# A change to a kernel

A Trainium2 kernel in raw Bass. Each change is traced through the code before it is run; then its result is given, and at the end why.

## The inputs

From the reference program:

~~~python
D_MODEL = 1024
BATCH = 1
SEQ = 256
DEPTH = 2
GRID_W = 64
CTX_LEN = 256
HEAD_DIM = 64
BLK = 128
WINDOW = 128
ROPE_THETA = 10000.0
EPS = 1e-6
NEG = -1e30
N_HEADS_A = 8
N_KV_A = 2
GROUP_A = N_HEADS_A // N_KV_A
N_HEADS_B = 8
N_KV_B = 2
GROUP_B = N_HEADS_B // N_KV_B
QA_W = N_HEADS_A * HEAD_DIM
KVA_W = N_KV_A * HEAD_DIM
QB_W = N_HEADS_B * HEAD_DIM
KVB_W = N_KV_B * HEAD_DIM
IN_AB = QA_W + 2 * KVA_W + QB_W + 2 * KVB_W
AB_SPLITS = (QA_W, QA_W + KVA_W, QA_W + 2 * KVA_W, QA_W + 2 * KVA_W + QB_W, QA_W + 2 * KVA_W + QB_W + KVB_W)
MIX_AB = QA_W + QB_W
N_HEADS_C = 8
DV_C = 2 * HEAD_DIM
IN_C = 3 * N_HEADS_C * DV_C
MIX_C = N_HEADS_C * DV_C
N_GROUPS = 4
EXPERTS_PER_GROUP = 8
N_EXPERTS = N_GROUPS * EXPERTS_PER_GROUP
TOP_K = 2
D_EXPERT = 512
N_EVEN = (DEPTH + 1) // 2
N_ODD = DEPTH // 2
NSA_HEADS = 8
NSA_KV_GROUPS = 2
NSA_HEAD_DIM = 64
NSA_BRANCHES = 3
CMP_BLOCK = 32
CMP_STRIDE = 16
CMP_HIDDEN = 256
SEL_BLOCK = 64
N_SELECT = 16
N_LOCAL = 2
MLA_HEADS = 8
def setup_inputs(seed=0):
    out = dict(first_inputs(seed))
    for name, value in second_inputs(seed + 1).items():
        if name != "x":
            out[name + "_2"] = value
    return out
def setup_inputs(seed=0):
    import zlib
    import numpy as np
    out = dict(_drawn_inputs(seed))
    spreads = {}
    factors = {'norm_mix': 3.235,
     'qn_a': 8.0,
     'kn_a': 8.0,
     'sink_a': 8.0,
     'qn_b': 8.0,
     'kn_b': 8.0,
     'qn_c': 6.568,
     'kn_c': 6.87,
     'lam_c': 2.722,
     'b_group': 5.61,
     'b_expert': 8.0,
     'cmp_pos_k_2': 7.8,
     'mla_q_norm_2': 8.0,
     'mla_kv_norm_2': 3.194,
     'nsa_out_norm_2': 4.353,
     'mla_out_norm_2': 4.192,
     'mlp_norm_2': 2.843}
    for name, (base, spread) in spreads.items():
        noise = np.random.default_rng([zlib.crc32(name.encode()), seed]).standard_normal(out[name].shape)
        drawn = base * np.exp(spread * noise) if base else spread * noise
        out[name] = __import__('jax').numpy.asarray(drawn.astype(out[name].dtype))
    for name, factor in factors.items():
        out[name] = (out[name] * factor).astype(out[name].dtype)
    return out
~~~

## The kernel

This version passes the check below. Parts that the changes do not touch are left out, as marked.

~~~python
from contextlib import ExitStack, contextmanager
import numpy as np
import concourse.bass as bass
from concourse import mybir
P = 128
D = 1024
KB = D // P
DEPTH = 2
SEQ = 256
CTX = 256
TOK = SEQ + CTX
HD = 64
# ... lines 13 to 20 left out
SCALE = HD ** -0.5
MLA_D = 96
MLA_SCALE = MLA_D ** -0.5
# ... lines 24 to 43 left out
EXPERT_LAPS = [(PAIRS - 1 - n) // 2 for n in LEAD_PAIRS]
# ... lines 45 to 63 left out
    at, out = 0, {}
    for name, width in spec:
# ... lines 66 to 68 left out
def constants():
    c = {}
    part = np.arange(P)
# ... lines 72 to 77 left out
    rows, cols = np.repeat(np.arange(4, dtype=np.float32), 64), np.tile(np.arange(64, dtype=np.float32), 4)
# ... lines 79 to 89 left out
    keep = np.concatenate([(end[None] <= q[t][:, None]) for t in range(2)], 1)
# ... lines 91 to 106 left out
        self.places, self.at, self.count, self.user = EARLY_PLACES, 0, 0, {}
    def resize(self, size):
        self.places, self.at = list(range(size)), 0
    def take(self):
        slot = self.places[self.at % len(self.places)]
        before = self.user.get(slot)
# ... lines 113 to 117 left out
    def __init__(self, sem, unit=1):
        self.sem, self.unit, self.n, self.laps = sem, unit, 0, []
# ... lines 120 to 127 left out
    def next(self, more=1):
        self.n += more
        return self.value()
# ... lines 131 to 142 left out
def build(nc, t):
# ... lines 144 to 148 left out
    with ctx:
        def sb(name, shape, dt=f32):
            return ctx.enter_context(nc.sbuf_tensor(name, shape, dt))
        def sem(name):
            return ctx.enter_context(nc.semaphore(name))
# ... lines 154 to 156 left out
        hT = sb("hT", [P, KB, TOK])
        hX = hT[:, 0:4, :].rearrange("p a (b n) -> p (a b) n", n=SEQ)
        gate = sb("gate", [P, 2, 2, D])
        rows = sb("rows", [P, 4, D])
        arena = sb("arena", [P, 18432])
        psum = ctx.enter_context(nc.psum_tensor("psum", [P, 8, 512], f32))
        def pa(name, at=0, width=None):
            o, w = par_at[name]
            return par[:, o + at:o + at + (width or w - at)]
        def co(name, at=0, width=None):
            o, w = con_at[name]
            return con[:, o + at:o + at + (width or w - at)]
# ... lines 169 to 187 left out
        sumsq = sb("sumsq", [P, 3, 8])
# ... lines 189 to 191 left out
        nbias, psums, esink, rden, mx = (sb(n, [P, 4, 8]) for n in ("nbias", "psums", "esink", "rden", "mx"))
# ... lines 193 to 198 left out
        probs = arena[:, 12288:14336].rearrange("p (b n) -> p b n", b=2)
        probsT = arena[:, 14336:16384].rearrange("p (b n) -> p b n", b=2)
# ... lines 201 to 207 left out
        oA = rows
# ... lines 209 to 251 left out
        PR = arena[:, 0:2 * IN2].rearrange("p (t n) -> p t n", t=2)
# ... lines 253 to 258 left out
        vBD = arena[:, 9152:9664].rearrange("p (h n) -> p h n", h=8)
# ... lines 260 to 272 left out
        gs = spare[:, 3392:3440].rearrange("p (t n) -> p t n", t=2)
# ... lines 274 to 280 left out
        G_ATTN, G_Q, G_KV, G_MIX, G_MLP = 0, 16, 20, 22, 38
# ... lines 282 to 299 left out
        params_in, consts_in, x_in, out_done = (sem(n) for n in ("params_in", "consts_in", "x_in", "out_done"))
        first_in = sem("first_in")
        zeroed = sem("zeroed")
        loaded = [sem(f"loaded{i}") for i in range(23)]
        used = sem("used")
        mm_v, v_free = sem("mm_v"), sem("v_free")
        mm_a, a_free = sem("mm_a"), sem("a_free")
        v_step, a_step, p_step = sem("v_step"), sem("a_step"), sem("p_step")
        c_ready, mod_row = sem("c_ready"), sem("mod_row")
        x_tile = sem("x_tile")
        x_ready, ss_ready, rs_done, xn_ready, gain_ready = (sem(n) for n in ("x_ready", "ss_ready", "rs_done", "xn_ready", "gain_ready"))
        hs_ready, hs_done, rows_ready = sem("hs_ready"), sem("hs_done"), sem("rows_ready")
        att_s, att_m, att_e, att_t, att_tv, att_ta, att_pv, att_o = (
            sem(n) for n in ("att_s", "att_m", "att_e", "att_t", "att_tv", "att_ta", "att_pv", "att_o"))
        ab_scored, ab_biased, ab_exp, ab_inverse, ab_spread, ab_copied, ab_turned, ab_tv, ab_ta, ab_pv, ab_out = (
            sem("ab_" + n) for n in ("scored", "biased", "exp", "inverse", "spread", "copied", "turned", "tv", "ta", "pv", "out"))
        c_scored, c_biased, c_exp, c_mixed, c_turned, c_ta, c_pv, c_out = (
            sem("c_" + n) for n in ("scored", "biased", "exp", "mixed", "turned", "ta", "pv", "out"))
# ... lines 318 to 323 stand in the diff
        x_fetched = [sem(f"x_fetched{b}") for b in range(2)]
        c_normed, c_squared, c_rooted, c_last = (sem("c_" + n) for n in ("normed", "squared", "rooted", "last"))
        value_product, value_sum, value_copied, value_made = (sem("value_" + n) for n in ("product", "sum", "copied", "made"))
        hrow_ready = sem("hrow_ready")
        x_half, route_ready, columns_stored, columns_in = sem("x_half"), sem("route_ready"), sem("columns_stored"), sem("columns_in")
        gate_columns, gate_turned, gate_taken, gate_stored = (
            sem("gate_" + n) for n in ("columns", "turned", "taken", "stored"))
        gate_in = [sem(f"gate_in{w}") for w in range(2)]
        kv_turned = sem("kv_turned")
        half_in, half_ready, half_used, relu_done, sums_ready = (sem(n) for n in ("half_in", "half_ready", "half_used", "relu_done", "sums_ready"))
        o_turned, o_taken, mix_ready, mix_done = (sem(n) for n in ("o_turned", "o_taken", "mix_ready", "mix_done"))
        rounds_ready = sem("rounds_ready")
        late = [{n: sem(f"late_{n}{l}") for n in ("loaded", "free", "product", "v", "a", "step", "round", "added")} for l in range(2)]
# ... lines 337 to 346 left out
        def steps_ab():
            out = []
            for tile in (2, 3, 0, 1):
                nk = 512 if tile >= 2 else 256
                wide = 512 // nk
                for kind in range(2):
                    for j in range(4 // wide):
                        out.append(dict(tile=tile, nk=nk, wide=wide, kind=kind, pair=j * wide, kv=2 * kind + j * wide // 2,
                                        first=j == 0, last=j == 4 // wide - 1, unit=len(out), head=2 * j * wide))
# ... lines 356 to 361 left out
        AB_WIDE = sum(g["nk"] == 512 for g in AB_STEPS)
        ADDS = [[(2, 0), (3, 0), (2, 1), (3, 1), (0, 0), (1, 0), (0, 1), (1, 1)], [(0, 0), (1, 0), (0, 1), (1, 1)]]
        C_STEPS = [(tile, h) for tile in range(2) for h in range(8)]
        def groups_2():
            out = []
            for m in (0, 1):
                nk = P * (m + 1)
                def half(x, h):
                    return x[64 * (h % 2):64 * (h % 2) + 64]
                q = [half(qT2, h)[:, h // 2, P * m:P * m + P] for h in range(8)]
# ... lines 372 to 378 stand in the diff
                        hs = list(range(h0, h0 + 1024 // nk))[:8]
                        g = dict(nk=nk, heads=hs, mask=(P * m, co("causal")), sink=None, dv=HD)
                        if kind != "mla":
                            hs = hs[0::2] + hs[1::2]
                            g.update(heads=hs, parted=True)
                        if kind == "mla":
                            g.update(scale=MLA_SCALE, out=oA[:, m, 512 + HD * h0:512 + HD * (hs[-1] + 1)],
                                     scores=[(qM[0:MLA_D, h, P * m:P * m + P], kM[0:MLA_D, h, 0:nk]) for h in hs],
# ... lines 387 to 395 stand in the diff
              dict(norm=[(0, 2, 1), (4, 4, 2)], v=(128, 128, 0), q=(256, 2, 4), k=(0, 0)),
              dict(norm=[(0, 4, 2), (4, 2, 3)], v=(384, 128, 128), q=(0, 2, 6), k=(256, 2))]
        def turn_bank(l, j):
            return 4 if j == 3 else 2 * ((11 * l + 9 + j // 2) % 2) + j % 2
        def score_at(g, u):
            half = len(g["heads"]) // 2
            return 512 * (u // half) + g["nk"] * (u % half) if g.get("parted") else g["nk"] * u
        def width(g):
            return g["nk"] * len(g["heads"])
# ... lines 405 to 408 left out
        def _(pool):
# ... lines 410 to 415 left out
            ss, hs, step = Tally(ss_ready), Tally(hs_ready), Tally(p_step)
# ... lines 417 to 421 left out
            def rsqrt_rows(nt):
                pool.wait_ge(ss_ready, ss.next())
                rsqrt(rstd[:, 0, 0:nt], sumsq[:, 0, 0:nt], D).then_inc(rs_done, 1)
            def rsqrt_half(r):
                pool.wait_ge(ss_ready, ss.next())
                rsqrt(rstd[:, 0, 2 * r:2 * r + 2], sumsq[:, 0, 2 * r:2 * r + 2], D).then_inc(rs_done, 1)
            def rsqrt_heads(jobs, n, width=8):
                for j in range(jobs):
                    pool.wait_ge(hs_ready, hs.next())
                    b = 1 + (hs.n - 1) % 2
                    rsqrt(rstd[:, b, 0:width], sumsq[:, b, 0:width], n).then_inc(hs_done, 1)
# ... lines 433 to 436 left out
            def mixes(l):
                for m in range(2):
                    pool.wait_ge(mix_ready, 2 * l + m + 1)
# ... lines 440 to 445 stand in the diff
                pool.wait_ge(c_out, 4 * q + 4)
                squares = blank[:, 0:512].rearrange("p (h n) -> p h n", h=4)
# ... lines 448 to 492 left out
            rsqrt_heads(2 * 2 + 2 * 4, HD)
# ... lines 494 to 498 left out
            for l in range(DEPTH):
                rsqrt_rows(2)
# ... lines 501 to 506 stand in the diff
                pool.wait_ge(ss_ready, ss.next())
                rsqrt(rstd[:, 0, m:m + 1], sumsq[:, 0, m:m + 1], D).then_inc(rs_done, 1)
        @block.scalar
        def _(act):
# ... lines 511 to 518 left out
            def so_far(sem):
                return own.setdefault(sem.name, Tally(sem)).next()
# ... lines 521 to 565 left out
            def norm(n, which, tiles):
                act.wait_ge(gain_ready, n + 1)
                for r in (1, 0)[2 - len(tiles) // 2:]:
                    cols = slice(SEQ * (len(tiles) // 2 - 1 - r), SEQ * (len(tiles) // 2 - r))
                    for k in (2, 6):
# ... lines 571 to 573 left out
                        for j in range(2):
                            inst = act.activation(dst[:, k + j, cols], bank[:, SEQ * j:SEQ * j + SEQ], ACT.Identity,
                                                  bias=modT[n // 2][:, 24 * which + k + j, r:r + 1], scale=gain[:, which, k + j, r:r + 1])
                        inst.then_inc(a_free, 1)
                        act.wait_ge(a_free, so_far(a_free))
            def norm2(g):
                for m in range(2):
                    act.wait_ge(mm_a, jobs.next())
                    bank = next_bank()
                    for j in range(4):
                        inst = act.activation(hT[:, 4 + j, P * m:P * m + P], bank[:, P * j:P * j + P], ACT.Copy, scale=g2[:, g + 4 + j:g + 5 + j])
# ... lines 585 to 596 stand in the diff
                    act.wait_ge(mm_a, jobs.next())
                    bank = next_bank()
                    for b in range(3):
                        g = G_Q + 2 * l + b if b < 2 else G_KV + l
                        inst = act.activation(cqT[:, b, P * m:P * m + P], bank[:, P * b:P * b + P], ACT.Copy, scale=g2[:, g:g + 1])
                    inst.then_inc(a_free, 1)
                def query_T(m):
                    act.wait_ge(mm_a, jobs.next())
                    act.activation(qT2[:, :, P * m:P * m + P], next_bank().rearrange("p (h n) -> p h n", h=4), ACT.Copy).then_inc(a_free, 1)
                def up_T(dst, m):
                    for j in range(2):
                        act.wait_ge(mm_a, jobs.next())
                        bank = next_bank()
                        act.activation(dst[0:MLA_D, 4 * j:4 * j + 4, P * m:P * m + P],
                                       bank[0:MLA_D, :].rearrange("p (h n) -> p h n", h=4), ACT.Copy).then_inc(a_free, 1)
                def keys_T(which, m):
                    act.wait_ge(mm_a, jobs.next())
                    act.activation(kSD[:, which, :, P * m:P * m + P], next_bank()[:, 0:256].rearrange("p (g n) -> p g n", g=2), ACT.Copy).then_inc(a_free, 1)
# ... lines 615 to 666 left out
            def heads_c():
                for c in range(4):
                    for tile in range(4) if c >= 2 else (2, 3):
# ... lines 670 to 673 left out
                        if c < 2:
                            cols = slice(P * (tile - 2), P * (tile - 2) + P)
                            act.activation(qC[:, 4 * c:4 * c + 4, cols], bank, ACT.Copy).then_inc(a_free, 1)
                            act.wait_ge(a_free, so_far(a_free))
                        else:
                            act.activation(kT[:, 4 * c - 8:4 * c - 4, P * tile:P * tile + P], bank, ACT.Copy).then_inc(a_free, 1)
                            act.wait_ge(a_free, so_far(a_free))
            def values_c():
# ... lines 682 to 688 stand in the diff
                    s = psum[:, 2 * (b % 2):2 * (b % 2) + 2, :].rearrange("p a n -> p (a n)")
                    if g["sink"] is not None:
                        act.activation(esink[:, b, 0:heads], mx[:, b, 0:heads], ACT.Exp)
                    for u in range(heads):
                        at = score_at(g, u)
                        inst = act.activation(probs[:, b % 2, nk * u:nk * u + nk], s[:, at:at + nk], ACT.Exp,
                                              bias=nbias[:, b, u:u + 1], scale=g["scale"], accum_out=psums[:, b, u:u + 1])
# ... lines 696 to 701 stand in the diff
                        act.activation(probsT[:, (turned.n - 1) % 2, 512:1024], psum[:, 5, :], ACT.Copy).then_inc(att_ta, 1)
                        act.wait_ge(att_ta, so_far(att_ta))
# ... lines 704 to 711 stand in the diff
                    act.wait_ge(ab_biased, n + 1)
                    nk, heads = g["nk"], 2 * g["wide"]
                    s = flat(2 * (n % 2))
                    if not g["kind"]:
                        act.activation(esink[:, b, 0:heads], mx[:, b, 0:heads], ACT.Exp)
                    for u in range(heads):
                        inst = act.activation(probs_ab[b][:, nk * u:nk * u + nk], s[:, nk * u:nk * u + nk], ACT.Exp,
                                              bias=nbias[:, b, u:u + 1], accum_out=psums[:, b, u:u + 1])
                    inst.then_inc(ab_exp, 1)
                def evac(n):
                    if AB_STEPS[n]["nk"] == 512:
                        act.wait_ge(ab_turned, n + 1)
                        act.activation(probsT[:, n % 2, 512:1024], psum[:, 5, :], ACT.Copy).then_inc(ab_ta, 1)
# ... lines 725 to 741 left out
            def attention_c():
                def exps(n):
                    b = n % 4
                    act.wait_ge(c_biased, n + 1)
                    for u in range(2):
                        inst = act.activation(probs_c[b][:, 512 * u:512 * u + 512], psum[:, 2 * (n % 2) + u, :], ACT.Exp,
                                              bias=nbias[:, b, u:u + 1], accum_out=psums[:, b, u:u + 1])
                    inst.then_inc(c_exp, 1)
# ... lines 750 to 768 left out
            def outputs_T(nt, gains=None):
                for k in range(1, KB, 2):
                    act.wait_ge(mm_a, jobs.next())
                    bank = next_bank()
                    scale = 1.0 if gains is None else gains[:, 0:1]
# ... lines 774 to 906 left out
            chunks.n += 4
            moe(1)
# ... lines 909 to 915 stand in the diff
                mlp()
                chunks.n += 32
            final_squares()
        @block.vector
        def _(dve):
            jobs, chunks = Tally(mm_v), Tally(used)
            heads_done, norms_done = Tally(hs_done), Tally(rs_done)
            scored, expd, turned, valued = Tally(att_s), Tally(att_e), Tally(att_t), Tally(att_pv)
# ... lines 924 to 926 left out
            def so_far(sem):
                return own.setdefault(sem.name, Tally(sem)).next()
# ... lines 929 to 943 left out
                dve.tensor_scalar(nsink[:, :], pa("sink"), -1.0, None, ALU.mult)
# ... lines 945 to 1050 left out
            def heads_ab():
                for j in range(12):
# ... lines 1053 to 1063 left out
                    keep = None
                    if b["v"]:
                        s0, w, d0 = b["v"]
                        keep = (vA[:, tile, d0:d0 + w], s0)
# ... lines 1068 to 1135 left out
            def attention(l, groups):
                def maxima(g):
                    dve.wait_ge(att_s, scored.next())
                    b, nk, heads = (scored.n - 1) % 4, g["nk"], len(g["heads"])
# ... lines 1140 to 1146 left out
                    if g["mask"]:
                        at, m = g["mask"]
                        w = m.shape[-1]
                        if g.get("parted"):
                            part = s[:, :, :, at:at + w]
                            m = m[:, None, None, :].to_broadcast([P, 2, heads // 2, w])
                        else:
                            part = s[:, :, at:at + w]
                            m = m[:, None, :].to_broadcast([P, heads, w])
                        dve.tensor_tensor(part, part, m, ALU.add).then_inc(v_step, 1)
# ... lines 1157 to 1159 left out
                    if g["sink"] is None:
                        dve.tensor_scalar(nbias[:, b, 0:heads], mx[:, b, 0:heads], -g["scale"], None, ALU.mult).then_inc(att_m, 1)
                        dve.wait_ge(att_m, so_far(att_m))
                    else:
                        h = g["sink"]
                        dve.scalar_tensor_tensor(nbias[:, b, 0:heads], mx[:, b, 0:heads], -g["scale"], nsink[:, h:h + heads], ALU.mult, ALU.min).then_inc(v_step, 1)
# ... lines 1166 to 1168 left out
                def evac(g):
                    dve.wait_ge(att_t, turned.next())
# ... lines 1171 to 1223 stand in the diff
                    dve.wait_ge(ab_scored, n + 1)
                    nk, heads = g["nk"], 2 * g["wide"]
                    s = flat(2 * (n % 2)).rearrange("p (u n) -> p u n", u=heads)
                    if g["kind"]:
                        dve.tensor_reduce(nbias[:, b, 0:heads], s, AX, ALU.max, negate=True).then_inc(ab_biased, 1)
                        return
                    if g["tile"] >= 2:
                        at = P if g["tile"] == 2 else 0
                        part = s[:, :, CTX + at:CTX + at + P]
                        m = co("window", at=SEQ * (g["tile"] - 2) + at, width=P)
                        dve.tensor_tensor(part, part, m[:, None, :].to_broadcast([P, heads, P]), ALU.add).then_inc(v_step, 1)
                        dve.wait_ge(v_step, so_far(v_step))
                    dve.tensor_reduce(mx[:, b, 0:heads], s, AX, ALU.max, negate=True).then_inc(v_step, 1)
                    dve.wait_ge(v_step, so_far(v_step))
                    sink = nsink[:, g["head"]:g["head"] + heads].rearrange("p (t s) -> p s t", s=2)
                    top, bias = (x[:, b, 0:heads].rearrange("p (s t) -> p s t", s=2) for x in (mx, nbias))
                    dve.tensor_tensor(bias, top, sink, ALU.min).then_inc(v_step, 1)
                    dve.wait_ge(v_step, so_far(v_step))
                    dve.tensor_tensor(top, bias, sink, ALU.subtract).then_inc(ab_biased, 1)
                def inverse(n):
# ... lines 1244 to 1246 left out
                    den = psums[:, b, 0:heads]
# ... lines 1248 to 1259 left out
                def finish(g):
                    dve.wait_ge(ab_copied, g["unit"] + 1)
                    dve.wait_ge(ab_pv, g["unit"] + 1)
                    cols = slice(P * g["tile"], P * g["tile"] + P)
                    dve.tensor_tensor(hT[:, 4 * g["kind"]:4 * g["kind"] + 4, cols], psum[:, 6, :].rearrange("p (k n) -> p k n", k=4),
                                      inv_rows.rearrange("p (k n) -> p k n", k=4), ALU.mult).then_inc(ab_out, 1)
# ... lines 1266 to 1278 left out
            def attention_c():
                def maxima(n):
                    dve.wait_ge(c_scored, n + 1)
                    s = flat(2 * (n % 2)).rearrange("p (u n) -> p u n", u=2)
                    dve.tensor_reduce(nbias[:, n % 4, 0:2], s, AX, ALU.max, negate=True).then_inc(c_biased, 1)
# ... lines 1284 to 1293 left out
                last = len(C_STEPS)
# ... lines 1295 to 1517 left out
            def moe(l):
# ... lines 1519 to 1653 left out
                add_pair(ADDS[l], last=True)
                dve.memset(mark[:, 0:1], 0.0).then_inc(x_ready, 1)
                dve.wait_ge(x_ready, so_far(x_ready))
            def scaled_T(dst, bank, g):
                return dve.tensor_tensor(dst, bank.rearrange("p (k n) -> p k n", k=4), g2[:, g:g + 4, None].to_broadcast([P, 4, P]), ALU.mult)
            def row_T(m, g):
                dve.wait_ge(mm_v, jobs.next())
                scaled_T(hT[:, 0:4, P * m:P * m + P], next_bank(), g).then_inc(v_free, 1)
# ... lines 1662 to 1668 stand in the diff
                dve.wait_ge(mix_done, 2 * l + 2)
                for h in range(2):
# ... lines 1671 to 1695 left out
            def project2(l):
# ... lines 1697 to 1717 left out
                def latent(m):
                    kept(m, LATENT)
                    q, kv, kr = (PR[:, m, at:at + n] for at, n in ((CQ2, 256), (CKV2, P), (KR2, 32)))
# ... lines 1721 to 1735 left out
                def query_up(m):
# ... lines 1737 to 1743 left out
                    part = q.rearrange("p (h n) -> p h n", h=8)[:, :, HD:MLA_D]
# ... lines 1745 to 1753 left out
                def kv_up(m):
                    k = k_rows[m].rearrange("p (h n) -> p h n", h=8)
                    for j in range(2):
                        kv = taken(m and j, 1).rearrange("p (h n) -> p h n", h=4)
# ... lines 1758 to 1794 left out
            def compress():
# ... lines 1796 to 1804 left out
                dve.wait_ge(v_free, so_far(v_free))
                dve.wait_ge(mm_v, jobs.next())
# ... lines 1807 to 1814 stand in the diff
                    inst.then_inc(v_step, 1)
                    dve.wait_ge(v_step, so_far(v_step))
# ... lines 1817 to 1940 left out
        def _(pe):
# ... lines 1942 to 1946 left out
            expd, tv, ta = Tally(att_e), Tally(att_tv), Tally(att_ta)
# ... lines 1948 to 2038 left out
            def raw_T(m, c):
# ... lines 2040 to 2043 left out
                def turn():
                    pe.wait_ge(*((x_tile, 9 + m) if c else (x_half, m + 1)))
                    pe.wait_ge(free, need)
                    for k in range(4):
                        inst = transpose(bank[:, P * k:P * k + P], X[:, 2 + m, 512 * c + P * k:512 * c + P * k + P])
                    inst.then_inc(mm_v if c else mm_a, 1)
                return turn
            def columns512(w, m, last, tokens=hT, meanwhile=None):
                turn = raw_T(*meanwhile) if meanwhile else None
# ... lines 2053 to 2061 left out
            def value_products():
# ... lines 2063 to 2071 left out
                def first(p, banks):
# ... lines 2073 to 2099 left out
            def heads(blocks, tiles_of, turn, modulate=False, context_behind=None, behind=None):
# ... lines 2101 to 2126 left out
                if behind:
                    first, rest = behind()
# ... lines 2129 to 2161 left out
                    inst = transpose(bank[:, P * j:P * j + P], R[b][:, P * j:P * j + P])
                inst.then_inc(mm_a, 1)
# ... lines 2164 to 2174 stand in the diff
                    if h:
                        pe.wait_ge(o_taken, 4 * l + 4)
                    for m in range(2):
                        for c in range(2):
                            pe.wait_ge(v_free, v_done.value(back=3))
                            bank = v_bank()
                            for i in range(4):
                                inst = pe.matmul(bank, hT[:, 4 * h + i, P * m:P * m + P], w[c][:, i, :], start=i == 0, stop=i == 3)
                            inst.then_inc(used if m else mm_v, 1)
# ... lines 2184 to 2189 stand in the diff
                pe.wait_ge(a_free, a_done.value())
                base = att_n[0]
                att_n[0] += len(groups)
                def scores(n):
                    g = groups[n]
                    if base + n >= 2:
                        pe.wait_ge(att_e, base + n - 1)
                    s = psum[:, 2 * ((base + n) % 2):2 * ((base + n) % 2) + 2, :].rearrange("p a n -> p (a n)")
                    order = range(len(g["scores"]))
                    if g.get("parted"):
                        order = [u for pair in zip(order[:len(order) // 2], order[len(order) // 2:]) for u in pair]
                    for u in order:
                        q, k = g["scores"][u]
                        at = score_at(g, u)
# ... lines 2204 to 2210 stand in the diff
                    p = probs[:, (base + n) % 2, :]
                    for b in range(width(groups[n]) // P):
                        inst = transpose(psum[:, 4 + b // 4, P * (b % 4):P * (b % 4) + P], p[:, P * b:P * b + P])
                    inst.then_inc(att_t, 1)
                def values(n):
# ... lines 2216 to 2243 stand in the diff
                pe.wait_ge(a_free, a_done.value())
                def half(x, s):
                    return x[64 * s:64 * s + 64]
                def scores(n):
                    g = AB_STEPS[n]
                    nk, cols = g["nk"], slice(P * g["tile"], P * g["tile"] + P)
                    if n >= 2:
                        pe.wait_ge(ab_exp, n - 1)
                    for t in range(g["wide"]):
                        for s in range(2):
                            inst = pe.matmul(psum[:, 2 * (n % 2) + s, nk * t:nk * t + nk], half(qT, s)[:, 4 * g["kind"] + g["pair"] + t, cols],
                                             half(kD, s)[:, g["kv"], 0:nk], start=True, stop=True)
                    inst.then_inc(ab_scored, 1)
# ... lines 2257 to 2269 left out
                def turn(n):
                    pe.wait_ge(ab_exp, n + 1)
                    if n:
                        evacuated(n)
                    p = probs_ab[n % 4]
                    for b in range(8):
                        inst = transpose(psum[:, 4 + b // 4, P * (b % 4):P * (b % 4) + P], p[:, P * b:P * b + P])
                    inst.then_inc(ab_turned, 1)
                def values(n):
# ... lines 2279 to 2283 left out
                    pT = probsT[:, n % 2, :].rearrange("p (s t b n) -> p s t b n", s=2, t=wide, b=blocks)
# ... lines 2285 to 2302 left out
            def attention_c():
                pe.wait_ge(value_made, 7)
                pe.wait_ge(a_free, a_done.value())
                def scores(n):
                    tile, h = C_STEPS[n]
                    if n >= 2:
                        pe.wait_ge(c_exp, n - 1)
                    for s in range(2):
                        x = slice(64 * s, 64 * s + 64)
                        inst = pe.matmul(psum[:, 2 * (n % 2) + s, :], qC[x, h, P * tile:P * tile + P], kT[x, h, :], start=True, stop=True)
                    inst.then_inc(c_scored, 1)
                def turn(n):
                    pe.wait_ge(c_mixed, n + 1)
                    if n >= 2:
                        pe.wait_ge(c_ta, n - 1)
                    for b in range(4):
                        inst = transpose(psum[:, 4 + n % 2, P * b:P * b + P], probs_c[n % 4][:, P * b:P * b + P])
                    inst.then_inc(c_turned, 1)
# ... lines 2321 to 2340 left out
            def output(tiles):
# ... lines 2342 to 2429 left out
            def moe(l):
# ... lines 2431 to 2439 left out
                if l:
# ... lines 2441 to 2444 left out
                    def part(m, c):
# ... lines 2446 to 2584 left out
            def turn(parts):
                pe.wait_ge(rows_ready, rws.next())
                for part in parts:
                    pe.wait_ge(a_free, a_done.value(back=3))
                    bank = a_bank()
                    for j, x in enumerate(part):
                        inst = transpose(bank[0:x.shape[-1], P * j:P * j + P], x)
                    inst.then_inc(mm_a, 1)
# ... lines 2593 to 2691 left out
            def mlp(l):
# ... lines 2693 to 2714 left out
                for c in range(8):
                    lower, upper = (x.rearrange("p (k n) -> p k n", k=2) for x in weights(2))
                    for j in range(2):
# ... lines 2718 to 2730 left out
                        if i < 15:
# ... lines 2732 to 2737 left out
                            p4 = product("p4", a22, t4, 4)
# ... lines 2739 to 2791 left out
        def _(sp):
# ... lines 2793 to 2812 left out
            def experts(l):
                def part(pair, j):
# ... lines 2815 to 2976 left out
    heads = np.concatenate([g[n][0] for n in ("qn_a", "kn_a", "qn_b", "kn_b", "qn_c", "kn_c")])
# ... lines 2978 to 3010 left out
~~~

## The check

Each version is built for the chip and then run in the instruction-level simulator with its race detector on. The run must end, and the outputs must be finite and agree with the reference within bounds. A version can fail by a data race, a semaphore race, a deadlock, NaN or inf, wrong values, a read of memory that it has not written, or a refusal by the build. The simulator fills memory that was never written with NaN and refuses most reads of bytes that still belong to an earlier tile.

## Change 1, to the kernel above

~~~diff
--- before.py
+++ after.py
@@ -318,6 +318,7 @@
         routed, exp_ready, chosen, pick_ready, sil_ready = (
             sem(n) for n in ("routed", "exp_ready", "chosen", "pick_ready", "sil_ready"))
         final_in, c_in = sem("final_in"), sem("c_in")
+        att_w, att_p, nsa_summed, nsa_squared, mix_sums = (sem(n) for n in ("att_w", "att_p", "nsa_summed", "nsa_squared", "mix_sums"))
         blanked, x_zeroed, x_placed, x_scattered, x_turned = (sem(n) for n in ("blanked", "x_zeroed", "x_placed", "x_scattered", "x_turned"))
         h_stored, table_in, slots_ready = sem("h_stored"), sem("table_in"), sem("slots_ready")
         first_gathered, second_ready = sem("first_gathered"), sem("second_ready")
@@ -372,7 +373,7 @@
                 parted = [0, 2, 4, 6, 1, 3, 5, 7]
                 out.append(dict(nk=16, heads=parted, mask=(0, co("cmp_add", at=16 * m, width=16)), sink=None, dv=HD, scale=SCALE,
                                 scores=[(q[h], half(kC, h)[:, h // 4, :]) for h in parted], pv_all=vBD, parted=True,
-                                gate=(m, 0), keep=co("cmp_keep", at=16 * m, width=1), out=oA[:, m, 0:512], first=True))
+                                gate=(m, 0), keep=co("cmp_keep", at=16 * m, width=1), kv=None))
                 for kind in ("sel", "win", "mla"):
                     w = 0 if kind == "sel" else 1
                     for h0 in range(0, 8, 1024 // nk):
@@ -387,9 +388,9 @@
                                      pv=[[VM[:, b, HD * h:HD * h + HD] for b in range(m + 1)] for h in hs])
                         else:
                             v0 = VW2 if w else VS2
-                            g.update(scale=SCALE, out=oA[:, m, HD * h0:HD * (h0 + len(hs))], gate=(m, 1 + w), first=False,
+                            g.update(scale=SCALE, gate=(m, 1 + w), kv=sorted({h // 4 for h in hs}),
                                      scores=[(q[h], half(kSD, h)[:, w, h // 4, 0:nk]) for h in hs],
-                                     pv=[[PR[:, b, v0 + HD * (h // 4):v0 + HD * (h // 4) + HD] for b in range(m + 1)] for h in hs])
+                                     v=[[PR[:, b, v0 + HD * kv:v0 + HD * kv + HD] for b in range(m + 1)] for kv in range(2)])
                         out.append(g)
             return out
         AB = [dict(norm=[(0, 8, 0)], v=None, q=(0, 4, 0), k=None),
@@ -440,6 +441,13 @@
                     rsqrt(rstd[:, 1 + m, 0:2], sumsq[:, 1 + m, 0:2], 512).then_inc(mix_done, 1)
             def latents():
                 rsqrt_heads(2, 256, 2)
+            def weighted(l):
+                weighed = [(n, g) for n, g in enumerate(groups_2()) if "gate" in g]
+                for i, (n, g) in enumerate(weighed):
+                    pool.wait_ge(att_w, len(weighed) * l + i + 1)
+                    b, heads, nk = (11 * l + n) % 4, len(g["heads"]), g["nk"]
+                    p = probs[:, b % 2, 0:heads * nk].rearrange("p (u n) -> p u n", u=heads)
+                    pool.tensor_tensor(p, p, rden[:, b, 0:heads, None].to_broadcast([P, heads, nk]), ALU.mult).then_inc(att_p, 1)
             def norm_four(q):
                 o = oA[:, q // 2, 512 * (q % 2):512 * (q % 2) + 512]
                 heads = o.rearrange("p (h n) -> p h n", h=4)
@@ -501,6 +509,7 @@
                 if not l:
                     pads2()
                 latents()
+                weighted(l)
                 mixes(l)
                 rsqrt_rows(2)
             for m in range(2):
@@ -585,12 +594,15 @@
                     inst.then_inc(a_free, 1)
                 squares([2, 3])
                 own[a_free.name].n += 2
+            def nsa_squares(l, m):
+                act.wait_ge(o_taken, 4 * l + m + 1)
+                act.activation(rows[:, m, 0:512], psum[:, 6, :], ACT.Square).then_inc(nsa_squared, 1)
             def mix_squares(l):
+                act.wait_ge(mix_sums, l + 1)
+                act.activation(sumsq[:, 1:3, 0], psum[:, 5, 0:2], ACT.Copy)
                 for m in range(2):
-                    for h in range(2):
-                        act.wait_ge(att_o, 11 * l + (4, 4, 9, 11)[2 * m + h])
-                        inst = act.activation(arena[:, 16384 + 1024 * m + 512 * h:16896 + 1024 * m + 512 * h], oA[:, m, 512 * h:512 * h + 512], ACT.Square, accum_out=sumsq[:, 1 + m, h:h + 1])
-                    inst.then_inc(mix_ready, 1)
+                    act.wait_ge(att_o, 3 * l + (1, 3)[m])
+                    act.activation(arena[:, 16384 + 1024 * m:16896 + 1024 * m], oA[:, m, 512:1024], ACT.Square, accum_out=sumsq[:, 1 + m, 1:2]).then_inc(mix_ready, 1)
             def project2(l):
                 act.wait_ge(zeroed, 2)
                 def latent_T(m):
@@ -682,7 +694,7 @@
                 for p in range(2):
                     act.wait_ge(value_product, 7 * p + 1)
                     act.activation(value_m1[p], psum[:, VALUE_BANKS[p][0], :], ACT.Copy).then_inc(value_copied, 1)
-            def attention(groups):
+            def attention(l, groups):
                 def exps(g):
                     act.wait_ge(att_m, exps_in.next())
                     b, nk, heads = (exps_in.n - 1) % 4, g["nk"], len(g["heads"])
@@ -696,6 +708,7 @@
                     inst.then_inc(att_e, 1)
                     act.wait_ge(att_e, so_far(att_e))
                 exps(groups[0])
+                exps(groups[1])
                 for n in range(len(groups)):
                     act.wait_ge(att_t, turned.next())
                     if width(groups[n]) == 1024:
@@ -704,8 +717,10 @@
                     else:
                         act.activation(mark[:, 1:2], par[:, 0:1], ACT.Copy).then_inc(att_ta, 1)
                         act.wait_ge(att_ta, so_far(att_ta))
-                    if n + 1 < len(groups):
-                        exps(groups[n + 1])
+                    if n + 2 < len(groups):
+                        exps(groups[n + 2])
+                    if n in (3, 9):
+                        nsa_squares(l, n // 9)
             def attention_ab():
                 def exps(n):
                     g, b = AB_STEPS[n], n % 4
@@ -909,7 +924,7 @@
             for l in range(DEPTH):
                 norm2(G_ATTN + KB * l)
                 project2(l)
-                attention(groups_2())
+                attention(l, groups_2())
                 mix_squares(l)
                 chunks.n += 4
                 norm2(G_MLP + KB * l)
@@ -1171,53 +1186,53 @@
                     w = min(512, width(g))
                     dve.tensor_copy(probsT[:, (turned.n - 1) % 2, 0:w], psum[:, 4, 0:w]).then_inc(att_tv, 1)
                     dve.wait_ge(att_tv, so_far(att_tv))
-                def output(g):
-                    dve.wait_ge(att_pv, valued.next())
-                    dve.wait_ge(att_e, expd.next())
-                    b, heads, dv = (valued.n - 1) % 4, len(g["heads"]), g["dv"]
-                    den = psums[:, b, 0:heads]
-                    if g["sink"] is not None:
-                        dve.tensor_tensor(den, den, esink[:, b, 0:heads], ALU.add).then_inc(v_step, 1)
-                        dve.wait_ge(v_step, so_far(v_step))
-                    dve.reciprocal(rden[:, b, 0:heads], den).then_inc(v_step, 1)
+                def weigh(n):
+                    g = groups[n]
+                    b, heads = (11 * l + n) % 4, len(g["heads"])
+                    dve.wait_ge(att_e, 11 * l + n + 1)
+                    r = rden[:, b, 0:heads]
+                    dve.reciprocal(r, psums[:, b, 0:heads]).then_inc(v_step, 1)
                     dve.wait_ge(v_step, so_far(v_step))
-                    o = psum[:, 6 + b % 2, 0:heads * dv].rearrange("p (u n) -> p u n", u=heads)
-                    r = rden[:, b, 0:heads]
                     if "keep" in g:
                         dve.tensor_scalar(r, r, g["keep"], None, ALU.mult).then_inc(v_step, 1)
                         dve.wait_ge(v_step, so_far(v_step))
-                    if "gate" in g:
-                        m, branch = g["gate"]
-                        h = g["heads"][0]
-                        chosen_gates = gs[:, m, 3 * h:3 * (h + heads)].rearrange("p (t s b) -> p s t b", s=2, b=3)[:, :, :, branch]
-                        dve.tensor_tensor(r.rearrange("p (s t) -> p s t", s=2), r.rearrange("p (s t) -> p s t", s=2), chosen_gates, ALU.mult).then_inc(v_step, 1)
-                        dve.wait_ge(v_step, so_far(v_step))
-                    if "gate" in g and not g["first"]:
-                        part = rows[:, 3, 0:heads * dv].rearrange("p (u n) -> p u n", u=heads)
-                        dve.tensor_tensor(part, o, r[:, :, None].to_broadcast([P, heads, dv]), ALU.mult).then_inc(v_step, 1)
-                        dve.wait_ge(v_step, so_far(v_step))
-                        out = g["out"].rearrange("p (t s n) -> p s t n", s=2, n=dv)
-                        dve.tensor_tensor(out, out, rows[:, 3, 0:heads * dv].rearrange("p (s t n) -> p s t n", s=2, n=dv), ALU.add).then_inc(att_o, 1)
-                        dve.wait_ge(att_o, so_far(att_o))
-                    elif g.get("parted"):
-                        dve.tensor_tensor(g["out"].rearrange("p (t s n) -> p s t n", s=2, n=dv), o.rearrange("p (s t) n -> p s t n", s=2),
-                                     rden[:, b, 0:heads].rearrange("p (s t) -> p s t", s=2)[:, :, :, None].to_broadcast([P, 2, heads // 2, dv]), ALU.mult).then_inc(att_o, 1)
-                        dve.wait_ge(att_o, so_far(att_o))
-                    else:
-                        dve.tensor_tensor(g["out"].rearrange("p (u n) -> p u n", u=heads), o,
-                                     rden[:, b, 0:heads, None].to_broadcast([P, heads, dv]), ALU.mult).then_inc(att_o, 1)
-                        dve.wait_ge(att_o, so_far(att_o))
+                    m, branch = g["gate"]
+                    h = min(g["heads"])
+                    chosen_gates = gs[:, m, 3 * h:3 * (h + heads)].rearrange("p (t s b) -> p s t b", s=2, b=3)[:, :, :, branch]
+                    dve.tensor_tensor(r.rearrange("p (s t) -> p s t", s=2), r.rearrange("p (s t) -> p s t", s=2), chosen_gates, ALU.mult).then_inc(att_w, 1)
+                    dve.wait_ge(att_w, so_far(att_w))
+                def output(n):
+                    g = groups[n]
+                    dve.wait_ge(att_pv, valued.next())
+                    dve.wait_ge(att_e, 11 * l + n + 1)
+                    b, heads = (11 * l + n) % 4, len(g["heads"])
+                    dve.reciprocal(rden[:, b, 0:heads], psums[:, b, 0:heads]).then_inc(v_step, 1)
+                    dve.wait_ge(v_step, so_far(v_step))
+                    o = psum[:, 7 - n // 10, 0:HD * heads].rearrange("p (u n) -> p u n", u=heads)
+                    dve.tensor_tensor(g["out"].rearrange("p (u n) -> p u n", u=heads), o,
+                                 rden[:, b, 0:heads, None].to_broadcast([P, heads, HD]), ALU.mult).then_inc(att_o, 1)
+                    dve.wait_ge(att_o, so_far(att_o))
+                def summed_T(m):
+                    dve.wait_ge(nsa_summed, 2 * l + m + 1)
+                    scaled_T(hT[:, 0:4, P * m:P * m + P], psum[:, 6, :], G_MIX + KB * l).then_inc(o_taken, 1)
+                def finish(n):
+                    if "gate" not in groups[n]:
+                        output(n)
+                    elif n in (2, 8):
+                        summed_T(n // 8)
                 maxima(groups[0])
+                maxima(groups[1])
                 for n in range(len(groups)):
-                    if n + 1 < len(groups):
-                        maxima(groups[n + 1])
+                    if "gate" in groups[n]:
+                        weigh(n)
+                    if n + 2 < len(groups):
+                        maxima(groups[n + 2])
                     evac(groups[n])
                     if n + 1 == len(groups):
-                        for j in range(3):
-                            output_T(l, j)
+                        output_T(l, 1)
                     if n:
-                        output(groups[n - 1])
-                output(groups[-1])
+                        finish(n - 1)
+                finish(len(groups) - 1)
             def attention_ab():
                 def maxima(n):
                     g, b = AB_STEPS[n], n % 4
@@ -1662,7 +1677,7 @@
                 dve.wait_ge(v_free, so_far(v_free))
             def output_T(l, j):
                 m, h = j // 2, j % 2
-                dve.wait_ge(o_turned, 4 * l + j + 1)
+                dve.wait_ge(o_turned, 2 * l + m + 1)
                 scaled_T(hT[:, 4 * h:4 * h + 4, P * m:P * m + P], psum[:, turn_bank(l, j), :], G_MIX + KB * l + 4 * h).then_inc(o_taken, 1)
             def mixed_output(l):
                 output_T(l, 3)
@@ -1807,8 +1822,8 @@
                 bank = next_bank()
                 kc = bank[:, 0:30].rearrange("p (g i) -> p g i", g=2)
                 dve.tensor_copy(kC[:, :, 0:15], kc)
-                dve.tensor_tensor(vBD, bank[:, None, 64:128].to_broadcast([P, 8, HD]),
-                                  co("block_diag")[:, :, None].to_broadcast([P, 8, HD]), ALU.mult).then_inc(v_free, 1)
+                dve.tensor_tensor(vBD.rearrange("p (t s) n -> p s t n", s=2), bank[:, None, None, 64:128].to_broadcast([P, 2, 4, HD]),
+                                  co("block_diag").rearrange("p (s t) -> p s t", s=2)[:, :, :, None].to_broadcast([P, 2, 4, HD]), ALU.mult).then_inc(v_free, 1)
                 dve.wait_ge(v_free, so_far(v_free))
             def mlp(l):
                 def step(inst):
@@ -2164,11 +2179,16 @@
             att_n = [0]
             def output_T(l, j):
                 m, h = j // 2, j % 2
-                pe.wait_ge(att_o, 11 * l + (4, 4, 9, 11)[j])
+                pe.wait_ge(att_o, 3 * l + (1, 3)[m])
                 for i in range(4):
                     inst = transpose(psum[:, turn_bank(l, j), P * i:P * i + P], oA[:, m, P * (4 * h + i):P * (4 * h + i) + P])
                 inst.then_inc(o_turned, 1)
             def mixed_output(l):
+                pe.wait_ge(nsa_squared, 2 * l + 2)
+                for m in range(2):
+                    for i in range(4):
+                        inst = pe.matmul(psum[:, 5, m:m + 1], rows[:, m, P * i:P * i + P], co("ones", width=1), start=i == 0, stop=i == 3)
+                inst.then_inc(mix_sums, 1)
                 pe.wait_ge(o_taken, 4 * l + 3)
                 for h in range(2):
                     w = [x.rearrange("p (k n) -> p k n", k=4) for x in weights(2)]
@@ -2184,6 +2204,7 @@
                             if (h, m, c) == (0, 0, 0):
                                 output_T(l, 3)
                             if h and m:
+                                pe.wait_ge(mix_ready, 2 * l + 2)
                                 row_T(c)
             def attention(l, groups):
                 pe.wait_ge(v_free, v_done.value())
@@ -2204,7 +2225,10 @@
                         inst = pe.matmul(s[:, at:at + g["nk"]], q, k, start=True, stop=True)
                     inst.then_inc(att_s, 1)
                 def turn(n):
-                    pe.wait_ge(att_e, base + n + 1)
+                    if "gate" in groups[n]:
+                        pe.wait_ge(att_p, 8 * l + sum("gate" in g for g in groups[:n]) + 1)
+                    else:
+                        pe.wait_ge(att_e, base + n + 1)
                     if base + n:
                         pe.wait_ge(att_tv, base + n)
                         pe.wait_ge(att_ta, base + n)
@@ -2216,28 +2240,46 @@
                     g = groups[n]
                     pe.wait_ge(att_tv, base + n + 1)
                     pe.wait_ge(att_ta, base + n + 1)
-                    if base + n >= 2:
-                        pe.wait_ge(att_o, base + n - 1)
-                    pT, dv, b = probsT[:, (base + n) % 2, :], g["dv"], 0
-                    o = psum[:, 6 + (base + n) % 2, :]
-                    if "pv_all" in g:
-                        inst = pe.matmul(o, pT[:, 0:P], g["pv_all"].rearrange("p h n -> p (h n)"), start=True, stop=True)
-                    for u, vs in enumerate(g.get("pv", [])):
-                        for m, vb in enumerate(vs):
-                            inst = pe.matmul(o[:, dv * u:dv * u + dv], pT[:, P * b:P * b + P], vb, start=m == 0, stop=m == len(vs) - 1)
-                            b += 1
-                    inst.then_inc(att_pv, 1)
+                    pT = probsT[:, (base + n) % 2, :]
+                    if "gate" not in g:
+                        if n == 9:
+                            pe.wait_ge(att_o, 3 * l + 1)
+                        if n == 10:
+                            pe.wait_ge(nsa_squared, 2 * l + 2)
+                        o, b = psum[:, 7 - n // 10, :], 0
+                        for u, vs in enumerate(g["pv"]):
+                            for m, vb in enumerate(vs):
+                                inst = pe.matmul(o[:, HD * u:HD * u + HD], pT[:, P * b:P * b + P], vb, start=m == 0, stop=m == len(vs) - 1)
+                                b += 1
+                        inst.then_inc(att_pv, 1)
+                        return
+                    o = psum[:, 6, :]
+                    if g["kv"] is None:
+                        if n:
+                            pe.wait_ge(nsa_squared, 2 * l + 1)
+                        v = g["pv_all"].rearrange("p h n -> p (h n)")
+                        for t in range(4):
+                            pe.matmul(o[:, P * t:P * t + P], v[:, P * t:P * t + P], pT[:, 0:P], start=t == 0, stop=False)
+                        return
+                    nb, last = g["nk"] // P, n in (2, 8)
+                    p4 = pT.rearrange("p (s t b n) -> p s t b n", s=2, b=nb, n=P)
+                    for i, kv in enumerate(g["kv"]):
+                        for b in range(nb):
+                            for s in range(2):
+                                inst = pe.matmul(o[64 * s:64 * s + 64, 256 * kv:256 * kv + 256], g["v"][kv][b], p4[:, s, 2 * i:2 * i + 2, b, :],
+                                                 start=False, stop=last and b == nb - 1 and kv == 1)
+                    if last:
+                        inst.then_inc(nsa_summed, 1)
                 scores(0)
+                scores(1)
                 for n in range(len(groups)):
-                    if n + 1 < len(groups):
-                        scores(n + 1)
+                    if n + 2 < len(groups):
+                        scores(n + 2)
+                    if n + 1 == len(groups):
+                        output_T(l, 1)
+                    turn(n)
                     if n:
                         values(n - 1)
-                    if n + 1 == len(groups):
-                        output_T(l, 0)
-                        output_T(l, 1)
-                    turn(n)
-                output_T(l, 2)
                 values(len(groups) - 1)
             def attention_ab():
                 pe.wait_ge(v_free, v_done.value())
~~~

### Trace

1. Hunks in order.
- New semaphores `att_w`, `att_p`, `nsa_summed`, `nsa_squared`, `mix_sums`.
- The cmp group loses `out`/`first` and gains `kv=None`. The sel/win groups gain `kv` and `v`.
- Pool `weighted`: scales `probs[:, b%2]` in place by `rden`; waits `att_w`, increments `att_p`. Called after `latents()`.
- ACT `nsa_squares` (bank 6 to `rows[:, m, 0:512]`), `mix_squares` (bank 5 to `sumsq[:, 1:3, 0]`).
- ACT `attention`: `exps` runs two groups ahead.
- DVE `weigh`, `output`, `summed_T`, `finish`; `maxima` runs two ahead.
- DVE `output_T` waits `o_turned` at `2*l+m+1`; `vBD` is permuted.
- PE `output_T`, `mixed_output` (ones matmul into bank 5), `turn` waits `att_p`, `values` uses banks 6/7, `scores` runs two ahead, `turn(n)` comes before `values(n-1)`.

2. Groups per layer. For m=0, nk=128, so `1024 // nk` = 8: 0 cmp, 1 sel, 2 win, 3 mla. For m=1, nk=256, four heads a group: 4 cmp, 5-6 sel, 7-8 win, 9-10 mla. That is 11 groups, 8 gated and 3 mla, matching `11*l`, `8*l` and `3*l`. Widths are 128 for groups 0 and 4, and 1024 for the rest.

3. Do the counts meet?
- `att_o`: `output(3)`, `output(9)`, `output(10)` give 1, 2, 3; the waits are `3*l + (1, 3)[m]`.
- `o_taken` in DVE order: `summed_T(0)` 1, `summed_T(1)` 2, `output_T(l,1)` 3, `output_T(l,3)` 4. `nsa_squares` waits `4*l+m+1`, and PE waits `4*l+3` and `4*l+4`.
- `o_turned` is 2 per layer, waited at `2*l+m+1`.
- `nsa_summed` and `nsa_squared` are 2 per layer.
Each target is reached by the intended instruction.

4. Does running two ahead deadlock? First trips, l=0:
- PE: `scores(0)`, `scores(1)`, `scores(2)` (waits `att_e >= 1`), `turn(0)` (waits `att_p >= 1`).
- DVE: `maxima(0)`, `maxima(1)`, `weigh(0)` (needs `att_e >= 1`), `maxima(2)`, `evac(0)`.
- ACT: `exps(0)`, `exps(1)`, then `att_t >= 1`.
`weigh(0)` gives `att_w` 1, pool gives `att_p` 1, and `turn(0)` runs. At n=1, `scores(3)` needs `att_e >= 2`, already given; `weigh(1)` and `turn(1)` follow.

Middle trip: `values(4)` waits `nsa_squared >= 1`. ACT gives it at n=3 after `att_t` 4, `exps(5)` and `o_taken >= 1`. `summed_T(0)` runs at DVE n=3 after `values(2)`, which PE issued at n=3, and `maxima(5)` needs only `scores(5)`, also PE n=3.

Last trips: ACT n=9 needs `o_taken >= 2` from `finish(8)`, after `values(8)` at PE n=9. PE n=10 runs `output_T(l,1)` with `att_o >= 1`. No cycle forms in the printed lines.

5. Can `exps(n+2)` overwrite `probs[:, n%2]` early? ACT issues it after `act.wait_ge(att_t, turned.next())` for group n, so `turn(n)` has finished reading. Pool's write finished before `turn(n)` through `att_p`. Pool's read follows `exps(n)` through `att_e`, `weigh` and `att_w`. The slot is covered.

6. Can `scores(n+2)` overwrite score banks `2*(n%2)`? `pe.wait_ge(att_e, base + n - 1)` for group n+2 asks for n+1, which is `exps(n)` complete, and `exps(n)` waited for `att_m` of `maxima(n)`. This closes the question.

7. Can `evac(n)` overwrite `probsT[:, n%2]` under `values(n-2)`? PE order is `turn(n-1)`, `values(n-2)`, `scores(n+2)`, `turn(n)`. The Trainium skill, "TensorE: Matmul & The Clock Gate", states that MATMULs start and end in program order and that a transpose is a MATMUL. So `att_t` for group n covers `values(n-2)`. Banks 4/5: `turn(n)` waits for `att_tv` and `att_ta` at `base + n`.

8. The 4-deep slots, `b = n % 4`.
- `psums[b]`: `exps(n+2)` rewrites the slot of group n-2, after `att_t` n+1. `turn(n)` waited `att_tv >= n`, which is `evac(n-1)`. For a gated group n-2, `weigh(n-2)` ended with `dve.wait_ge(att_w, so_far(att_w))` before that copy, so the read is ordered.
- The mla group 3: `output(3)` reads `psums[:, 3, 0:8]` in `dve.reciprocal(rden[:, b, 0:heads], psums[:, b, 0:heads])`. It is called as `finish(n - 1)` at DVE n=4, after `evac(groups[4])`.
- The next writer of slot 3 is `exps(7)`, since 7 % 4 = 3: `accum_out=psums[:, b, u:u + 1]` for u = 0..3. It is issued at ACT n=5.

9. Is `exps(7)` ordered after the reciprocal in `output(3)`? Its waits are `att_t >= 6`, the engine's own `att_ta`, and `act.wait_ge(att_m, exps_in.next())`, which is `att_m >= 8`. `turn(5)` waits `att_tv >= 5`, which is `evac(4)` and precedes `output(3)`. It also waits `att_p` for group 5, which follows `weigh(5)` at DVE n=5, after `output(3)` ended with `dve.wait_ge(att_o, so_far(att_o))`. `maxima(7)` is later still. The suspicion closes. Likewise `rden[:, 3]` is rewritten by `weigh(7)` on the same engine. Pool's read of `rden[b]` for group n finishes before `turn(n)`, hence before `evac(n)` and `weigh(n+4)`.

10. Bank 6, accumulation. `values(0)` has `start=t == 0`: the first matmul clears the bits over 128 partitions, and t=1..3 overwrite on disjoint columns. The Trainium skill, "PSUM — Partial Sum Buffer", names this idiom. Sel and win then add with `start=False`. The two `s` halves start at partitions 0 and 64 with K=128, so they are column tiles, not row tiles. Layout check: head 2t+s sits at column block t, partition half s. For group 6, heads [4,6,5,7], kv=[1], i=0, `p4[:, s, 0:2]` holds pairs 2 and 3, which are columns 256:512. `vBD` as `(t s)` gives 128 columns per pair. The layouts agree.

11. Bank 6, engines. DVE reads after `nsa_summed`, ACT after `o_taken`. `values(4)` and `values(10)` wait for `nsa_squared`. Bank 7: `values(9)` waits `att_o >= 3*l+1`.

12. `output_T(l,1)` writes `turn_bank(l,1)`: for l=0, 2*((9+0)%2)+1 = 3; for l=1, 2*(20%2)+1 = 1. That is group 9's score pair. It is issued at PE n=10, after `turn(9)` waited for `att_e` of group 9. Group 10 holds the other pair. No overlap.

13. Bank 5 in `mixed_output`. PE writes `psum[:, 5, m:m+1]` after `values(10)` waited for `att_ta`, so ACT's last copy is done. ACT reads it after `mix_sums`. That Copy carries no increment; the next ACT instructions write `sumsq[:, 1+m, 1:2]`, other bytes, and increment `mix_ready`. The PSUM page gives ScalarE a strict FIFO queue; whether a later completion covers the Copy for pool's read, the Trainium skill does not say. Can PE then write bank 5 during that read? `output_T(l,3)` uses bank 4. `row_T` waits `mix_ready >= 2*l+2`. The banks of `v_bank()` are left out.

14. `rows[:, m, 0:512]` is disjoint from `oA[:, m, 512:1024]`. PE reads it after `nsa_squared >= 2*l+2`. The spec behind `co("ones")` is left out. Pool operands are all SBUF, and the PSUM writes are fp32. `weigh` reads `gs` ahead of any `att_pv`; the writer of `gs` is left out.

15. Weighing. No deadlock, count error or certain race follows from the printed lines. The riskiest new access is the ACT Copy `sumsq[:, 1:3, 0]` from bank 5: its read is opened by `act.wait_ge(mix_sums, l + 1)`, and later bank use is held by `pe.wait_ge(mix_ready, 2 * l + 2)`, resting on ACT order for the Copy itself. The version is expected to pass, with a reported data race there as the main alternative.

Verdict before the run: it passes the check (chance of passing: 66 in 100).

### Result

The version passed the check. It also gave the right result on a Trainium2 chip.

## Why change 1 passed

A near version failed with a data race:

~~~text
PsumBankConflict: PSUM bank conflict (core 0): Activation READ(psum) and the earlier DVE READ(psum) both use PSUM bank 6, partitions 0-31, and nothing orders them: the earlier instruction is DVE instruction #1308 and engine Activation is only synchronized with DVE instructions through #1306.
Prior Instruction I-4685 : DVE TensorTensor wait:S[nsa_summed]>=1 out=[dt.float32@hT_set:[[4096, 128], [512, 4], [1, 128]]] in=[dt.float32@psum_set+3072:[[4096, 128], [1, 512]], dt.float32@g2_set+22:[[56, 128], [1, 4], [0, 128]]] op=AluOpType.mult  update:S[o_taken]++1
[cut]
~~~

From that version to this one (the hunks that bear on the fault; 3 others are left out):

~~~diff
--- before.py
+++ after.py
@@ -596,5 +596,5 @@
                 own[a_free.name].n += 2
             def nsa_squares(l, m):
-                act.wait_ge(nsa_summed, 2 * l + m + 1)
+                act.wait_ge(o_taken, 4 * l + m + 1)
                 act.activation(rows[:, m, 0:512], psum[:, 6, :], ACT.Square).then_inc(nsa_squared, 1)
             def mix_squares(l):
@@ -2255,5 +2257,4 @@
                     if g["kv"] is None:
                         if n:
-                            pe.wait_ge(o_taken, 4 * l + 1)
                             pe.wait_ge(nsa_squared, 2 * l + 1)
                         v = g["pv_all"].rearrange("p h n -> p (h n)")
~~~

Bank 6 has two readers on different engines once the gated branches are summed: DVE's `scaled_T(hT[:, 0:4, ...], psum[:, 6, :], G_MIX + KB * l)` in `summed_T`, and ACT's `Square` in `nsa_squares`. The deciding rule is in the Trainium skill, "PSUM — Partial Sum Buffer": two engines on one bank and 32-partition quadrant at the same time collide, even when both only read. The message agrees with it.

In the near version both readers waited on `nsa_summed` at `2 * l + m + 1`, which orders each after PE but not against the other. The prior instruction I-4685 waits `nsa_summed>=1`, reads `psum_set+3072` (6 × 512, bank 6) and `g2_set+22` (`G_MIX`, l=0), and increments `o_taken`: it is `summed_T(0)`. The Activation read is cut from the message and is likely `nsa_squares(0, 0)`.

Here `act.wait_ge(o_taken, 4 * l + m + 1)` puts the square after that DVE read: `o_taken` reaches 1 at `summed_T(0)` and 2 at `summed_T(1)`, then 5 and 6 in layer 1. The chain is PE, DVE, ACT, PE. Because `nsa_squared >= 2 * l + 1` now implies `o_taken >= 4 * l + 1`, PE's `pe.wait_ge(o_taken, 4 * l + 1)` before `values(4)` could be dropped without exposing DVE's read.

The trace in hindsight. Steps 3 and 11 decided it: "ACT after `o_taken`", counts 1 and 2. Step 11 did not state that two reads collide, and step 15 ranked the bank 5 Copy as riskiest, while the near version broke at bank 6.

Step 8's "`b = n % 4`" is false for l=1: the slot is `(11 * l + n) % 4`, so groups 3 and 7 share slot 2 there; the distance of four groups stands. The `n%2` of steps 5 to 7 is false for l=1 in the same way, since the code takes `(base + n) % 2` and 11 is odd; the distance of two groups stands.

Resting on left-out lines: step 4 ("needs only `scores(5)`"), steps 13 and 15 (`v_bank()`), step 14 (`co("ones")`, `gs`). The detector reported nothing for the Copy without an increment; the right chip result does not prove that ordering.

To carry over. When a change gives one PSUM bank a second reader on another engine, check that one reader waits on the other's completion increment; both waiting on the matmul's semaphore leaves a read-against-read bank conflict.
